# A change to a kernel

A Trainium2 kernel in raw Bass. Each change is traced through the code before it is run; then its result is given, and at the end why.

## The inputs

From the reference program:

~~~python
D_MODEL = 1024
BATCH = 1
SEQ = 1024
DEPTH = 1
DEC_BATCH = 8
DEC_SEQ = 16
PAST_LEN = 512
CHUNK = 64
HEAD_DIM = 64
A_HEADS = 8
A_KV_HEADS = 2
A_GROUP = A_HEADS // A_KV_HEADS
WINDOW = 128
WINDOW_CHUNKS = WINDOW // CHUNK
B_HEADS = 4
B_VDIM = 2 * HEAD_DIM
N_MEM = 256
X_HEADS = 4
X_HEAD_DIM = D_MODEL // X_HEADS
D_FF = 4 * D_MODEL
ROPE_THETA = 10000.0
EPS = 1e-6
Q_BLOCK = 128
A_Q = A_HEADS * HEAD_DIM
A_KV = A_KV_HEADS * HEAD_DIM
B_QK = B_HEADS * 2 * HEAD_DIM
B_V = B_HEADS * B_VDIM
D_IN = A_Q + 2 * A_KV + 2 * B_QK + B_V
D_MIX = A_Q + B_V
kernel_name = "hybrid_swa_sink_diffattn_stream_step"
_drawn_inputs = setup_inputs
def setup_inputs(seed: int = 0) -> dict:
    key = jax.random.key(seed)
    ks = jax.random.split(key, 32)
    f32 = jnp.float32
    nrm = lambda k, shape, scale: jax.random.normal(k, shape, f32) * scale
    gain = lambda k, shape: 1.0 + 0.02 * jax.random.normal(k, shape, f32)
    return {
        "x_prompt": nrm(ks[0], (BATCH, SEQ, D_MODEL), 1.0),
        "x_sample": nrm(ks[1], (DEC_BATCH, DEC_SEQ, D_MODEL), 1.0),
        "cache_swa_k": nrm(ks[2], (DEPTH, DEC_BATCH, WINDOW, A_KV_HEADS, HEAD_DIM), 1.0),
        "cache_swa_v": nrm(ks[3], (DEPTH, DEC_BATCH, WINDOW, A_KV_HEADS, HEAD_DIM), 1.0),
        "cache_diff_k": nrm(ks[4], (DEPTH, DEC_BATCH, PAST_LEN, B_HEADS, 2, HEAD_DIM), 1.0),
        "cache_diff_v": nrm(ks[5], (DEPTH, DEC_BATCH, PAST_LEN, B_HEADS, B_VDIM), 1.0),
        "cache_mem_k": nrm(ks[6], (DEPTH, DEC_BATCH, N_MEM, X_HEADS, X_HEAD_DIM), 1.0),
        "cache_mem_v": nrm(ks[7], (DEPTH, DEC_BATCH, N_MEM, X_HEADS, X_HEAD_DIM), 1.0),
        "mem_prompt": nrm(ks[8], (BATCH, N_MEM, D_MODEL), 1.0),
        "g_attn": gain(ks[9], (DEPTH, D_MODEL)),
        "w_in": nrm(ks[10], (DEPTH, D_MODEL, D_IN), D_MODEL ** -0.5),
        "a_sinks": nrm(ks[11], (DEPTH, A_HEADS), 1.0),
        "lam_q1": nrm(ks[12], (DEPTH, HEAD_DIM), 0.1),
        "lam_k1": nrm(ks[13], (DEPTH, HEAD_DIM), 0.1),
        "lam_q2": nrm(ks[14], (DEPTH, HEAD_DIM), 0.1),
        "lam_k2": nrm(ks[15], (DEPTH, HEAD_DIM), 0.1),
        "g_subln": gain(ks[16], (DEPTH, B_VDIM)),
        "w_out": nrm(ks[17], (DEPTH, D_MIX, D_MODEL), D_MIX ** -0.5),
        "g_mem": gain(ks[18], (DEPTH, D_MODEL)),
        "w_xkv": nrm(ks[19], (DEPTH, D_MODEL, 2 * D_MODEL), D_MODEL ** -0.5),
        "g_cross": gain(ks[20], (DEPTH, D_MODEL)),
        "w_xq": nrm(ks[21], (DEPTH, D_MODEL, D_MODEL), D_MODEL ** -0.5),
        "w_xo": nrm(ks[22], (DEPTH, D_MODEL, D_MODEL), D_MODEL ** -0.5),
        "g_mlp": gain(ks[23], (DEPTH, D_MODEL)),
        "w_up": nrm(ks[24], (DEPTH, D_MODEL, D_FF), D_MODEL ** -0.5),
        "w_down": nrm(ks[25], (DEPTH, D_FF, D_MODEL), D_FF ** -0.5),
        "g_final": gain(ks[26], (D_MODEL,)),
    }
def setup_inputs(seed=0):
    import zlib
    import numpy as np
    out = dict(_drawn_inputs(seed))
    spreads = {}
    factors = {'g_attn': 2.848,
     'a_sinks': 8.0,
     'lam_q2': 8.0,
     'g_subln': 5.172,
     'g_mem': 2.902,
     'g_cross': 8.0,
     'g_mlp': 3.461,
     'g_final': 2.788}
    for name, (base, spread) in spreads.items():
        noise = np.random.default_rng([zlib.crc32(name.encode()), seed]).standard_normal(out[name].shape)
        drawn = base * np.exp(spread * noise) if base else spread * noise
        out[name] = __import__('jax').numpy.asarray(drawn.astype(out[name].dtype))
    for name, factor in factors.items():
        out[name] = (out[name] * factor).astype(out[name].dtype)
    return out
~~~

## The kernel

This version passes the check below. Parts that the changes do not touch are left out, as marked.

~~~python
from contextlib import ExitStack
import concourse.bass as bass
from concourse import mybir
F32 = mybir.dt.float32
F32R = mybir.dt.float32r
ALU = mybir.AluOpType
ACT = mybir.ActivationFunctionType
AX = mybir.AxisListType
P = 128
D = 1024
KD = D // P
SEQ, DECB, DECS = 1024, 8, 16
PT = SEQ // P
TT = PT + 1
TOK = TT * P
# ... lines 16 to 18 left out
MT = NMEM // P
UC = 256
# ... lines 21 to 34 left out
CROSSS = [("crosss", pr, 0) for pr in range(DECB // 2)]
MIXED = [s for n, c in enumerate(CROSS) for s in ([c, CROSSS[n // 4]] if n % 4 == 1 else [c])]
HEADS_1 = DIFF[:2 * PT]
BANDED = SWA[:4] + SWAS + SWA[4:]
# ... lines 39 to 41 left out
STEPS = HEADS_1 + BANDED + HEADS_2 + MIXED
I_BAND = len(HEADS_1)
I_D2 = I_BAND + len(BANDED)
I_X = I_D2 + len(HEADS_2)
I_END = len(STEPS)
STEP_NO = {s: i for i, s in enumerate(STEPS)}
# ... lines 48 to 50 left out
HALVES = {"swa": 2, "swas": 1, "diff": 2, "diffs": 1, "cross": 1, "crosss": 1}
# ... lines 52 to 63 left out
H_AT = running(HALVES[s[0]] for s in STEPS)
# ... lines 65 to 73 left out
PREP[I_BAND + 2].append((("q_swa", PT), 7))
for _t in range(2, PT):
# ... lines 76 to 79 left out
PREP[I_D2] += [(("q8", 0), 7), (("k8", 0), 7)]
for _g in range(4):
    PREP[I_D2 + 2].append((("mem", _g), 7))
for _b in range(DECB):
    for _g in range(4):
        PREP[STEP_NO[DIFFS[_b]] - 2 + _g // 2].append((("kc_diff", 4 * _b + _g), 7))
PREP[I_LAST + 4].append((("mix8", 0), 7))
for _m in range(DECB + 1):
    for _g in range(4):
        _i = -2 if _m < 3 else STEP_NO[CROSSS[(_m - 3) // 2]] + (4 * ((_m - 3) % 2) + _g) // 2
        PREP[_i].append((("k_x", 4 * _m + _g), 2 + _g % 2))
_ORDER = [*range(I_X), -2, *range(I_X, I_END)]
PREP_LIST = [(i, what, bank) for i in _ORDER for what, bank in PREP[i]]
PREP_NO = {what: n for n, (_, what, _) in enumerate(PREP_LIST)}
UNIT_ORDER = [7, 5, 3, 2, 0, 1, 8, 6, 4]
Q_BESIDE, Q_KV, Q_OUT = 3 * TT, 9 * TT, 9 * TT + 8 * MT
def _dealt():
# ... lines 97 to 100 left out
    beside, q = {i: () for i in range(I_X + 2)}, Q_BESIDE
# ... lines 102 to 104 left out
        q += n
    assert q == Q_KV, q
    for i in KV_BESIDE:
        beside[i] = (*beside[i], q)
# ... lines 109 to 115 stand in the diff
I_KV_DONE = BESIDE_AT[Q_OUT - 1]
def beside_bank(q):
    i = BESIDE_AT[q]
    if i < I_BAND:
        return 1 + 2 * (q % 2) if STEPS[i][2] < 4 else 7
    if i < I_D2:
# ... lines 122 to 127 left out
def build(nc, a, o):
    ctx = ExitStack()
    with ctx:
# ... lines 131 to 136 left out
        def region(*sets):
            out = []
            for n, tensors in enumerate(sets):
                guards = [nc.sbuf_tensor(*t) for t in tensors]
                if n < len(sets) - 1:
                    out.append([whole(g.__enter__()) for g in guards])
                    for g in reversed(guards):
                        g.__exit__(None, None, None)
                else:
                    out.append([whole(ctx.enter_context(g)) for g in guards])
            return out
# ... lines 148 to 155 left out
        def passing(stack, name, shape, dt=F32):
            return whole(stack.enter_context(nc.sbuf_tensor(name, shape, dt)))
        w_raw = sb("w_raw", [P, 2, UE])
        w_hi = sb("w_hi", [P, 2, UE], F32R)
        w_lo = sb("w_lo", [P, 2, UE], F32R)
        (hv_a,), (kc_swa, vc_swa), (head_raw,), (scaled,) = region(
            [("head_v01", [P, 2, PT, P], F32)],
            [("kc_swa", [P, DECB, P], F32), ("vc_swa", [P, DECB, P], F32)],
            [("head_raw", [P, 2, PT, P], F32)], [("scaled", [P, 2, D], F32)])
        gain = sb("gain", [P, D])
# ... lines 166 to 190 left out
        orstd = sb("orstd", [P, 4, 4])
        osum8 = sb("osum8", [P, DECB])
        ovar8 = sb("ovar8", [P, DECB])
# ... lines 194 to 204 stand in the diff
            ostage = passing(attn, "ostage", [P, 4, 256])
            with ExitStack() as early:
                x_in = passing(early, "x_in", [P, 4, D])
            probs = passing(attn, "probs", [P, 2, 2048])
            turned = passing(attn, "turned", [P, 2, 1024])
            with ExitStack() as band:
                rope_tab = passing(band, "rope_tab", [P, TT * 96])
                rope_a = passing(band, "rope_a", [P, UC])
                rope_b = passing(band, "rope_b", [P, UC])
                with ExitStack() as pair:
                    heads_a = passing(pair, "heads_a", [P, 2, 4, SEQ], F32R)
                with ExitStack() as keys:
                    k_raw_swa = passing(keys, "k_raw_swa", [P, TT, P])
                ktc_swa = passing(band, "ktc_swa", [P, DECB, P])
                between = passing(band, "between", [P, TT * P - DECB * P])
                q_raw = passing(band, "q_raw", [P, 2, 512])
                kt_swa = passing(band, "kt_swa", [P, TOK])
                apart = passing(band, "apart", [P, 4 * SEQ - 2 * TOK - 1024])
                qt_swa = passing(band, "qt_swa", [P, 2, 4, P])
                v_swa = passing(band, "v_swa", [P, TT, P])
                vn_swa = passing(band, "vn_swa", [P, DECB, P])
                zs = passing(band, "zs", [P, DECB, P])
            with ExitStack() as full:
# ... lines 228 to 233 stand in the diff
            [("qx_stage", [P, 4, CH], F32)],
            [("p_x", [P, 2, 512], F32), ("pt_x", [P, 2, 512], F32), ("zx", [P, KD, DECB, 32], F32),
             ("oc", [P, 2, 256], F32)],
            [("sq", [P, 2, GF, CH], F32), ("hid_hi", [P, 2, GF, CH], F32R), ("hid_lo", [P, 2, GF, CH], F32R)])
        (v_x, kt_x, v_x2), (h,) = region(
            [("v_x", [P, 2, MT, D], F32), ("kt_x", [P, 2, KD, NMEM], F32), ("v_x2", [P, D], F32)],
            [("h", [P, TT, D], F32)])
        ktc_diff = [ktc_b[:, p] for p in range(2)]
        q8, k8 = qk8[:, 0, :], qk8[:, 1, :]
        memx = vc_diff[:, :, :].rearrange("p (m a) n -> p m (a n)", m=MT)
        memsc = ktc_b[:, 1].rearrange("p (m a) n -> p m (a n)", m=MT)
        gain_mem = mix8[:, :]
        head_q, head_k = head_raw[:, 0], head_raw[:, 1]
        head_v = [hv_a[:, 0], hv_a[:, 1], hv_b[:, 0], hv_b[:, 1]]
        head_set = [heads_a[:, 0], heads_a[:, 1], heads_b, heads_g]
        q_hi, q_lo, k_hi, k_lo = ([t[:, n, :] for t in head_set] for n in range(4))
        mix_t = gain[:, 0:512].rearrange("p (k t) -> p k t", k=4)
        o8 = [half[:, 512:1024].rearrange("p (b d) -> p b d", b=4)[:, b, :] for half in (gain, mix8) for b in range(4)]
        o8_rows = [half[:, 512:1024].rearrange("p (b d) -> p b d", b=4) for half in (gain, mix8)]
        kraws = [w_raw[:, n, :].rearrange("p (t n) -> p t n", t=MT) for n in range(2)]
        free_hi, free_lo = x_hi[:, :], x_lo[:, :]
        def v_mem(m, kb):
            if m == 0:
                return v_x[:, 0, kb, :]
            return (v_x[:, 1, kb, :], free_hi[:, kb * D:(kb + 1) * D], (v_x2, gain)[kb][:, :])[(m - 1) % 3]
# ... lines 259 to 267 left out
        qx = [scaled[:, p, :].rearrange("p (k t) -> p k t", k=KD) for p in range(2)]
        banks = ctx.enter_context(nc.psum_tensor("banks", [P, 8 * 512], F32))
        ps = [banks[:, 512 * i:512 * i + 512] for i in range(8)]
# ... lines 271 to 276 left out
        s_whi = sem("s_whi")
        s_wlo = sem("s_wlo")
# ... lines 279 to 286 left out
        s_xhi = sem("s_xhi")
        s_xt = sem("s_xt")
        s_gemm = sem("s_gemm")
        s_evac = sem("s_evac")
        s_rope = sem("s_rope")
        s_store = [sem(f"s_store{i}") for i in range(4)]
        s_cache = sem("s_cache")
        s_h = sem("s_h")
        s_h1 = sem("s_h1")
        s_h_mid = sem("s_h_mid")
        s_h_late = sem("s_h_late")
# ... lines 298 to 322 left out
        s_prep = sem("s_prep")
        s_prepev = sem("s_prepev")
        s_headhi = sem("s_headhi")
        s_sc = sem("s_sc")
# ... lines 327 to 340 left out
        s_out = sem("s_out")
# ... lines 342 to 348 left out
        s_mix8d = sem("s_mix8d")
# ... lines 350 to 364 left out
        Q_IN, Q_XQ = 0, Q_OUT + 4 * TT
        Q_XO = Q_XQ + 24
        Q_END = Q_XO + 4 * TT
        F_N1, F_MIX, F_N2, F_N3, F_FIN = 0, 9, 18, 27, 36
# ... lines 369 to 415 left out
        sk_s = o["swa_k_sample"].rearrange("l b s h d -> (l b) s (h d)")
        sv_s = o["swa_v_sample"].rearrange("l b s h d -> (l b) s (h d)")
        def stores(q):
# ... lines 419 to 422 left out
            if q >= Q_KV:
                c, t = divmod(q - Q_KV, MT)
                dst = mem_k if c < 4 else mem_v
# ... lines 426 to 444 left out
            dst = p_dst[rows] if t < PT else s_dst
# ... lines 446 to 476 left out
        def scores_before(i, j):
            first = I_X if i >= I_X else 0
# ... lines 479 to 503 left out
        def out_bank(i):
            if i >= I_X:
                return ps[6 + i % 2]
            return ps[6][:, 0:256]
# ... lines 508 to 511 left out
        PHASES = ((None, 0, I_X), (-2, I_X, I_END))
        block = ctx.enter_context(nc.Block())
        @block.sync
        def _(sp):
            def load_unit(u):
                if u >= 2:
                    sp.wait_ge(s_wlo, u - 1)
                sp.dma_start(w_raw[:, u % 2, :].rearrange("p (k n) -> p k n", k=KD), units[u])\
                    .then_inc(s_raw[u % 2], 16)
            def load_tile(f, src):
                if f >= 4:
                    sp.wait_ge(s_xs, f - 3)
                sp.dma_start(x_in[:, f % 4, :], src).then_inc(s_x[f % 4], 16)
            def load_gain(name):
                g = a[name] if name == "g_final" else a[name][0]
                sp.dma_start(gain[:, :], g.partition_broadcast(P)).then_inc(s_gain, 16)
            def x_tile(t):
                return x_prompt[t * P:(t + 1) * P, :] if t < PT else x_sample
            def load_constants():
# ... lines 531 to 533 left out
                    sp.dma_start(lam_in[:, n, :], a[name][0].partition_broadcast(P)).then_inc(s_const, 16)
                sp.dma_start(sink[:, :], a["a_sinks"][0].partition_broadcast(P)).then_inc(s_const, 16)
                sp.dma_start(sink_row[:, :], a["a_sinks"][0].unsqueeze(1).to_broadcast([8, DECS])).then_inc(s_const, 16)
                sp.dma_start(subln[:, :], a["g_subln"][0].partition_broadcast(P)).then_inc(s_const, 16)
# ... lines 538 to 545 stand in the diff
            load_tile(4, x_tile(4))
            load_unit(1)
            for t in range(5, TT):
                load_tile(t, x_tile(t))
# ... lines 550 to 559 left out
            def load_stream_keys(b, half):
                if b >= 1:
                    sp.wait_ge(s_prep, PREP_NO[("kc_diff", 4 * b - 4 + 2 * half + 1)] + 1)
                rows = slice(2 * half * P, 2 * half * P + 2 * P)
                sp.dma_start(kc_diff[:, 2 * half:2 * half + 2, :],
                             a["cache_diff_k"][0, b, rows].rearrange("(t p) h c d -> p t (h c d)", p=P))\
                    .then_inc(s_kd[half], 16)
            def load_stream_values(b):
# ... lines 568 to 571 left out
                sp.dma_start(vc_diff, a["cache_diff_v"][0, b].rearrange("(t p) h d -> p t (h d)", p=P))\
                    .then_inc(s_vd, 16)
                sp.dma_start(vn_diff[0:DECS], dv_s[b * DECS:(b + 1) * DECS, :]).then_inc(s_vd, 16)
            def load_head_queries_keys(hd):
# ... lines 576 to 580 left out
                for dst, src in ((head_q, q_diff_d[0:SEQ, cs]), (head_k, dk_p[:, cs])):
                    sp.dma_start(dst, src.rearrange("(t p) n -> p t n", p=P)).then_inc(s_head_in[hd % 2], 16)
# ... lines 583 to 585 left out
            sp.wait_ge(s_tr, 2 * F_MIX)
# ... lines 587 to 589 left out
            sp.wait_ge(s_av, PT)
            wait_stored(3)
            sp.dma_start(k_raw_swa, kv_swa_d[:, 0:P].rearrange("(t p) n -> p t n", p=P)).then_inc(s_kv_in, 16)
            sp.dma_start(kc_swa, a["cache_swa_k"].rearrange("l b s h d -> s (l b) (h d)")).then_inc(s_kv_in, 16)
# ... lines 594 to 596 left out
            sp.wait_ge(s_sc, H_AT[I_BAND])
            sp.dma_start(v_swa, kv_swa_d[:, P:2 * P].rearrange("(t p) n -> p t n", p=P)).then_inc(s_v_in, 16)
            sp.dma_start(vn_swa[0:DECS], kv_swa_d[SEQ:TOK, P:2 * P].rearrange("(b q) n -> q b n", q=DECS))\
# ... lines 600 to 602 left out
            sp.dma_start(vc_swa, a["cache_swa_v"].rearrange("l b s h d -> s (l b) (h d)")).then_inc(s_swa_in, 16)
            for n in range(3, 8):
                load_band_queries(n)
            sp.wait_ge(s_gemm, Q_KV)
# ... lines 607 to 618 left out
            load_head_values(3, s_head_in)
            load_head_queries_keys(3)
            for b in range(DECB):
                if b + 1 < DECB:
# ... lines 623 to 631 stand in the diff
                    i = STEP_NO[("diff", 3, t)]
                    sp.wait_ge(s_ostore[slot_of(i)], 16 * (ostore_no[i] // 4 + 1))
# ... lines 634 to 649 stand in the diff
            sp.dma_start(h1_d.rearrange("(t p) n -> p t n", p=P), h[:, :, :]).then_inc(s_h1, 16)
            def load_memory_keys(m):
                if m >= 3:
                    sp.wait_ge(s_prep, PREP_NO[("k_x", 4 * (m - 2) + 3)] + 1)
                src = mem_k if m == 0 else a["cache_mem_k"][0, m - 1].rearrange("s h d -> s (h d)")
                for kb in range(MT):
                    sp.dma_start(k_raw(m, kb), src[kb * P:(kb + 1) * P, :]).then_inc(sem_of(s_kx, m)[0], 16)
            def load_memory_values(m):
# ... lines 658 to 661 left out
                src = mem_v if m == 0 else a["cache_mem_v"][0, m - 1].rearrange("s h d -> s (h d)")
                for kb in range(MT):
                    sp.dma_start(v_mem(m, kb), src[kb * P:(kb + 1) * P, :]).then_inc(sem_of(s_vx, m)[0], 16)
            def load_queries(t):
# ... lines 666 to 668 left out
                if n > 2:
                    sp.wait_ge(s_sc, H_AT[STEP_NO[("cross", t - 2, 1)] + 1])
                sp.dma_start(qx[n % 2], qx_d[:, t * P:(t + 1) * P].rearrange("(k p) t -> p k t", p=P))\
                    .then_inc(s_qx[n % 2], 16)
            load_unit(U_XQ + 2)
# ... lines 674 to 678 left out
            load_unit(U_XQ + 3)
            load_unit(U_XO)
# ... lines 681 to 686 left out
            sp.wait_ge(s_gemm, Q_XO)
# ... lines 688 to 707 left out
            for t in range(TT):
                sp.dma_start(h[:, t, :], h1_d[t * P:(t + 1) * P, :]).then_inc(s_hback[t], 16)
                if t == 1:
                    load_unit(U_XO + 1)
            load_gain("g_mlp")
            for u in range(U_XO + 2, U_MLP):
                load_unit(u)
# ... lines 715 to 731 left out
            load_gain("g_final")
            for t in range(TT):
                sp.wait_ge(s_y, t + 1)
                dst = y_prompt[t * P:(t + 1) * P, :] if t < PT else y_sample
                sp.dma_start(dst, h[:, t, :]).then_inc(s_yd[t % 2], 16)
            sp.wait_ge(s_yd[0], 16 * 5)
            sp.wait_ge(s_yd[1], 16 * 4)
        @block.gpsimd
# ... lines 740 to 748 stand in the diff
                pool.tensor_scalar(rstd[:, n:n + 1], sumsq[:, n:n + 1], 1.0 / D, EPS, ALU.mult, ALU.add).then_inc(s_var, 1)
                pool.wait_ge(s_var, n + 1)
                pool.tensor_tensor(rstd[:, n:n + 1], rstd[:, n:n + 1], mhalf[:, 0:1], ALU.pow).then_inc(s_rstd, 1)
            def store(q):
                pool.wait_ge(s_evac, q + 1)
                src = stage if q < Q_XQ else qx_stage
                for dst, part in stores(q):
                    staged = src[:, q % 4, part]
                    if len(dst.shape) == 3 and dst.shape[0] == P:
                        staged = staged.rearrange("p (g d) -> p g d", d=HD)
                    pool.dma_start(dst, staged).then_inc(s_store[q % 4], 16)
            for t in range(TT):
                rsqrt(F_N1 + t)
                if t >= 2:
# ... lines 763 to 768 stand in the diff
                pool.tensor_scalar(rstd[:, cs], sumsq[:, cs], 1.0 / D, EPS, ALU.mult, ALU.add).then_inc(s_mvar, 1)
                pool.wait_ge(s_mvar, 1)
                pool.tensor_tensor(rstd[:, cs], rstd[:, cs], mhalf[:, 0:MT], ALU.pow).then_inc(s_mrstd, 1)
# ... lines 772 to 780 left out
            def store_heads(i):
                kind, x, y = STEPS[i]
                pool.wait_ge(s_out, i + 1)
                k = slot_of(i)
                if kind == "swa":
                    dst = mix_d[x * P:(x + 1) * P, 0:512].rearrange("p (v j d) -> p v j d", v=2, j=2)[:, :, y, :]
                    pool.dma_start(dst, ostage[:, k, :].rearrange("p (v d) -> p v d", v=2)).then_inc(s_ostore[k], 16)
                    return
                dst = mix_d[y * P:(y + 1) * P, 512 + x * P:512 + (x + 1) * P]
                pool.dma_start(dst, ostage[:, k, 0:dst.shape[1]]).then_inc(s_ostore[k], 16)
            for i in range(I_X + 3):
                if i == I_BAND + 1:
                    pool.wait_ge(s_sc, H_AT[I_BAND])
                    pool.memset(zs, 0.0).then_inc(s_zero, 1)
                if i == I_D2 - 2:
                    pool.wait_ge(s_gemm, Q_KV)
                    pool.memset(zd, 0.0).then_inc(s_zero, 1)
                if i == I_D2 + 1:
# ... lines 799 to 804 left out
                if i == I_LAST + 7:
                    pool.wait_ge(s_prepev, PREP_NO[("mix8", 0)] + 1)
                    pool.dma_start(mix_d[SEQ:TOK, 0:512], mix8[:, 0:512]).then_inc(s_mix8d, 16)
                    pool.wait_ge(s_mix8, 1)
                    for hd in range(4):
                        dst = mix_d[SEQ:TOK, 512 + hd * P:512 + (hd + 1) * P].rearrange("(h b q) d -> h q b d", h=2, q=DECS)
                        for n in range(2):
                            pool.dma_start(dst[n], o8_rows[n][32 * hd:32 * hd + DECS]).then_inc(s_mix8d, 16)
# ... lines 813 to 826 left out
            pool.wait_ge(s_cache, 32)
# ... lines 828 to 830 left out
        def _(act):
            def copy(out, in_, **kw):
                return nc.scalar.activation(out, in_, ACT.Copy, **kw)
            def split_hi(u):
                act.wait_ge(s_raw[u % 2], 16 * (u // 2 + 1))
                if u >= 2:
                    act.wait_ge(s_gemm, last_step(u - 2) + 1)
                copy(w_hi[:, wslot(u), :], w_raw[:, u % 2, :]).then_inc(s_whi, 1)
            def square(f):
                n = norm_no(f)
                if f < F_MIX:
# ... lines 842 to 846 left out
                nc.scalar.activation(scaled[:, f % 2, :], feed_source(f), ACT.Square,
                                     accum_out=sumsq[:, n:n + 1]).then_inc(s_sq, 1)
            def turned_hi(f, tok):
                for j in range(2):
# ... lines 851 to 857 stand in the diff
                    .then_inc(s_raw[u % 2], 16)
            def roped_hi(q):
                n = roped_turn(q)
                if n is not None:
                    act.wait_ge(s_rt, n + 1)
                    copy(roped_sets(n)[0], roped_out(n), scale=1.0 if n < PT else HD ** -0.5).then_inc(s_rthi, 1)
# ... lines 864 to 892 left out
            def prep_out(n):
                what, k = PREP_LIST[n][1]
                src = ps[PREP_LIST[n][2]]
# ... lines 896 to 914 left out
                elif what == "head":
                    hd, g = divmod(k, 4)
                    dst = (q_hi if g < 2 else k_hi)[hd]
# ... lines 918 to 939 left out
            def turned_out(i):
                kind, x, y = STEPS[i]
                dst = turned[:, i % 2, :] if i < I_X else pt_x[:, i % 2, :]
                if i >= 2:
                    act.wait_ge(s_av, i - 1)
                for g in range(turn_groups(STEPS[i])):
                    n = G_AT[i] + g
                    src = ps[4 + n % 2]
# ... lines 948 to 962 left out
            def exps(i, between):
# ... lines 964 to 966 left out
                for j in range(HALVES[kind]):
                    s, p = score_parts(i, j), prob_parts(i, j)
                    act.wait_ge(s_negmax, H_AT[i] + j + 1)
# ... lines 970 to 981 left out
            def out_act(i):
# ... lines 983 to 987 left out
                if kind == "cross":
                    act.wait_ge(s_av, i + 1)
                    copy(xt_hi[:, 4 * y:4 * y + 4, x * P:(x + 1) * P],
                         out_bank(i).rearrange("p (k t) -> p k t", k=4)).then_inc(s_ohi, 1)
                if kind == "crosss":
                    act.wait_ge(s_oct, x + 1)
                    copy(sample_columns(xt_hi, x), turned_back(i)).then_inc(s_ohi, 1)
            def attention(before, first, end):
                for what, _ in PREP.get(before, ()):
                    prep_out(PREP_NO[what])
                for i in range(first, end + 3):
                    if first == 0 and i == I_LAST + 5:
                        act.wait_ge(s_out, I_LAST + 1)
                        act.wait_ge(s_prepev, PREP_NO[("mix8", 0)] + 1)
# ... lines 1002 to 1006 left out
                    def outputs():
                        if first <= i - 2 < end and STEPS[i - 2][0] != "crosss":
                            out_act(i - 2)
                    if first <= i - 3 < end and STEPS[i - 3][0] == "crosss":
                        out_act(i - 3)
                    if first <= i - 2 < end:
# ... lines 1013 to 1019 left out
                    else:
                        outputs()
                    if i == I_D2:
                        mem_squares()
                    for q in BESIDE.get(i, ()) if first == 0 else ():
                        if q in UNIT_AT:
                            unit_begun(UNIT_AT[q])
                    if i == I_KV_DONE:
                        unit_begun(U_OUT)
            attention(*PHASES[0])
# ... lines 1030 to 1036 stand in the diff
            split_hi(U_XQ)
            def norm_beside(feed, end):
                for t in range(TT):
                    act.wait_ge(s_evac, end - TT + t + 1)
# ... lines 1041 to 1048 left out
            act.wait_ge(s_gemm, Q_XO)
# ... lines 1050 to 1060 left out
            def hidden_hi(ci, parity, free):
# ... lines 1062 to 1064 left out
                for b in range(GF):
                    act.wait_ge(s_up, ci * 2 + (b + 1))
                    nc.scalar.activation(sq[:, parity, b, :], ps[2 * parity + b][:, 0:CH], ACT.Relu).then_inc(s_relu, 1)
# ... lines 1068 to 1082 left out
            split_up_hi(0, 0, (s_gemm, last_step(U_MLP - 2) + 1))
            norm_beside(F_N3, Q_END)
            split_down_hi(0, (s_gemm, Q_END))
            hidden_hi(0, 0, None)
            hidden_hi(1, 1, None)
            split_up_hi(1, 1, (s_gemm, Q_END))
# ... lines 1089 to 1096 left out
        def _(dve):
# ... lines 1098 to 1107 left out
            def scale(f, gains):
# ... lines 1109 to 1111 left out
                V.scalar_tensor_tensor(scaled[:, f % 2, :], feed_source(f), rstd[:, n:n + 1], gain[:, :],
                                       ALU.mult, ALU.mult).then_inc(s_xs, 1)
            def turned_lo(f, tok):
                for j in range(2):
# ... lines 1116 to 1122 stand in the diff
            def finish_projection(q):
                bank = bank_of(q)
                dve.wait_ge(s_gemm, q + 1)
                if q >= 4:
# ... lines 1127 to 1131 left out
                if not n:
                    V.tensor_copy(stage[:, q % 4, :], bank[:, 0:UC]).then_inc(s_evac, 1)
# ... lines 1134 to 1140 left out
                dve.wait_ge(s_evac, q)
# ... lines 1142 to 1148 left out
                V.tensor_tensor(stage[:, q % 4, 0:n], ra, rb, ALU.add).then_inc(s_evac, 1)
            def add_residual(q, first):
                c, t = divmod(q - first, TT)
                dst = h[:, t, c * UC:(c + 1) * UC]
                dve.wait_ge(s_gemm, q + 1)
                V.tensor_tensor(dst, dst, ps[q % 4][:, 0:UC], ALU.add).then_inc(s_evac, 1)
            def stage_cross_queries(q):
                dve.wait_ge(s_gemm, q + 1)
                if q >= Q_XQ + 4:
                    dve.wait_ge(s_store[q % 4], store_goal[q - 4])
                V.tensor_scalar(qx_stage[:, q % 4, :], ps[q % 4][:, 0:CH], NMEM ** -0.5, None, ALU.mult).then_inc(s_evac, 1)
# ... lines 1160 to 1212 left out
            def row_max(i, parts):
                kind, x, y = STEPS[i]
                for j in parts:
                    s = score_parts(i, j)
                    dve.wait_ge(s_sc, H_AT[i] + j + 1)
# ... lines 1218 to 1263 left out
            def out_dve(i):
# ... lines 1265 to 1278 left out
                elif kind == "swas":
                    for kv in range(2):
                        for par in range(2):
                            src = bank[64 * kv:64 * kv + 64, 0:P].rearrange("p (j r q) -> p j r q", r=2, q=DECS)
# ... lines 1283 to 1287 left out
                else:
                    dve.wait_ge(s_ohi, i - I_X + 1)
                    if kind == "cross":
                        src = bank.rearrange("p (k t) -> p k t", k=4)
# ... lines 1292 to 1296 left out
                last.then_inc(s_out, 1)
# ... lines 1298 to 1309 left out
            def head_low(n):
                k = PREP_LIST[n][1][1]
                hd, g = divmod(k, 4)
                src = ps[PREP_LIST[n][2]]
                cs = slice(512 * (g % 2), 512 * (g % 2) + 512)
                dve.wait_ge(s_headhi, k - 8 + 1)
                if g < 2:
                    V.scalar_tensor_tensor(q_lo[hd][:, cs], src, HD ** -0.5, q_hi[hd][:, cs].bitcast(F32),
                                           ALU.mult, ALU.subtract).then_inc(s_prepev, 1)
                else:
                    V.tensor_tensor(k_lo[hd][:, cs], src, k_hi[hd][:, cs].bitcast(F32),
                                    ALU.subtract).then_inc(s_prepev, 1)
            def attention(before, first, end):
                for i in range(first, end + 3):
                    if first == 0 and i == I_LAST + 6:
# ... lines 1325 to 1329 left out
                    if i == first == I_X:
                        row(V.memset(zx[:, :, :, :], 0.0))
                        dve.wait_ge(s_qx[0], 16)
                        src = qx[0].rearrange("p k (b r q) -> p k b r q", r=2, q=DECS)
                        for r in range(2):
                            V.tensor_copy(zx[:, :, r::2, 16 * r:16 * r + 16], src[:, :, :, r, :]).then_inc(s_zx, 1)
# ... lines 1336 to 1338 left out
                    if first <= i - 3 < end:
                        out_dve(i - 3)
                    if first <= i - 1 < end:
# ... lines 1342 to 1346 left out
                                head_low(PREP_NO[what])
                            if what[0] == "mem":
                                mem_low(PREP_NO[what])
                    if i == I_D2 + 1:
                        scale_mem()
                    for q in BESIDE.get(i, ()) if first == 0 else ():
                        finish_beside(q)
                    if i == I_KV_DONE:
                        split_lo(U_OUT + 1)
                    if first <= i - 2 < end and STEPS[i - 2][0] == "crosss":
                        own_stream(i - 2)
            attention(*PHASES[0])
            dve.wait_ge(s_h, 16 * 3)
            for t in range(TT):
                if t == 4:
                    dve.wait_ge(s_h_mid, 16 * 3)
                if t == 7:
                    dve.wait_ge(s_h_late, 16 * 3)
                turned_lo(F_MIX + t, t * P)
                if t >= 1:
                    add_residual(Q_OUT + t - 1, Q_OUT)
# ... lines 1368 to 1372 left out
            for q in range(Q_OUT + TT - 1, Q_XQ):
                add_residual(q, Q_OUT)
                c, t = divmod(q - Q_OUT, TT)
# ... lines 1376 to 1422 left out
            def add_down(ci, odd, c, after=None):
                for d in range(6):
                    t, half = 3 * c + d // 2, d % 2
                    dst = h[:, t, 512 * half:512 * half + 512]
                    dve.wait_ge(s_down, ci * 6 + (d + 1))
                    V.tensor_tensor(dst, dst, ps[4 + (6 * (3 * odd + c) + d) % 4], ALU.add).then_inc(s_hadd, 1)
# ... lines 1429 to 1458 left out
                final_scale(t)
        @block.tensor
        def _(pe):
# ... lines 1462 to 1467 stand in the diff
                    pe.wait_ge(s_xs, norm_no(f) + 1)
                for j in range(2):
                    n = 2 * f + j
                    if n >= 4:
# ... lines 1472 to 1478 stand in the diff
                out = bank_of(q)
                if (q < Q_BESIDE or q >= Q_OUT) and q > 3:
                    pe.wait_ge(s_evac, q - 3)
# ... lines 1482 to 1486 left out
                last.then_inc(s_gemm, 1)
            def project_beside(q):
# ... lines 1489 to 1492 left out
                if q >= Q_BESIDE:
                    before = beside_before_on_bank(q)
                    if before is not None:
                        pe.wait_ge(s_evac, before + 1)
                    scored = halves_on(beside_bank(q), min(BESIDE_AT[q], I_X - 1))
# ... lines 1498 to 1503 left out
                if q < Q_KV:
                    project(q, u, xt_hi, xt_lo, t * P)
# ... lines 1506 to 1535 left out
            def turn_roped(q):
# ... lines 1537 to 1539 left out
                pe.wait_ge(s_evac, q + 1)
# ... lines 1541 to 1549 left out
            def prep(n):
# ... lines 1551 to 1554 left out
                if b == 7 and on_bank_7:
                    pe.wait_ge(s_evac, on_bank_7[-1] + 1)
# ... lines 1557 to 1580 left out
                elif what == "mix8":
                    pe.wait_ge(s_out, I_LAST + 1)
# ... lines 1583 to 1603 left out
            def scores(i):
                kind, x, y = STEPS[i]
                if i == 0:
                    pe.wait_ge(s_evac, Q_BESIDE)
                if i == I_BAND:
                    pe.wait_ge(s_prepev, PREP_NO[("kc_swa", 1)] + 1)
                if kind == "swas":
                    pe.wait_ge(s_prepev, PREP_NO[("q_swa", PT)] + 1)
                if kind == "swa" and y == 0:
                    pe.wait_ge(s_prepev, PREP_NO[("q_swa", x)] + 1)
                if kind == "diff" and x == 0:
                    pe.wait_ge(s_rtlo, PT + y + 1)
                if kind == "diff" and x >= 2 and y == 0:
                    pe.wait_ge(s_prepev, PREP_NO[("head", 4 * x + 3)] + 1)
                if kind == "diffs":
                    pe.wait_ge(s_prepev, PREP_NO[("kc_diff", 4 * x + 3)] + 1)
# ... lines 1620 to 1626 left out
                if kind == "swa":
                    first = max(x - 1, 0)
                    for v in range(2):
# ... lines 1630 to 1632 left out
                        if beside_on(i, v) is not None:
                            pe.wait_ge(s_evac, beside_on(i, v))
                    for g in range(2):
                        for v in range(2):
# ... lines 1637 to 1639 left out
                            if g == 1:
                                last.then_inc(s_sc, 1)
                    return
                if kind == "diff":
                    for j in range(2):
# ... lines 1645 to 1647 left out
                        if beside_on(i, j) is not None:
                            pe.wait_ge(s_evac, beside_on(i, j))
                    n, ts = (y + 1) * P, slice(y * P, (y + 1) * P)
                    for k0 in range(0, n, 512):
                        k1 = min(n, k0 + 512)
                        for m, (q, k) in enumerate(((q_hi[x], k_hi[x]), (q_lo[x], k_hi[x]), (q_hi[x], k_lo[x]))):
                            for j in range(2):
# ... lines 1655 to 1657 left out
                                if m == 2 and k1 == n:
                                    last.then_inc(s_sc, 1)
                    return
                for j in range(HALVES[kind]):
# ... lines 1662 to 1665 left out
                    if beside_on(i, j) is not None:
                        pe.wait_ge(s_evac, beside_on(i, j))
# ... lines 1668 to 1692 left out
                    last.then_inc(s_sc, 1)
            def turn_probs(i):
                kind, x, y = STEPS[i]
                pe.wait_ge(s_comb, i + 1)
                if i == 0:
                    pe.wait_ge(s_rtlo, 2 * PT)
# ... lines 1699 to 1721 left out
            def values(i):
                kind, x, y = STEPS[i]
                pe.wait_ge(s_at, G_AT[i + 1])
                if i < I_X:
                    if i >= 1:
                        pe.wait_ge(s_out, i)
                else:
                    pe.wait_ge(s_out, i - 1)
                out = out_bank(i)
                pt = turned[:, i % 2, :] if i < I_X else pt_x[:, i % 2, :]
                if kind == "swa":
                    pe.wait_ge(s_v_in, 16)
                    kbs = [1] if x == 0 else [0, 1]
                    for g in range(4):
                        v = g // 2
                        for kb in kbs:
                            blk = g if x == 0 else 2 * g + kb
# ... lines 1739 to 1784 left out
            def turn_back(i):
# ... lines 1786 to 1788 left out
                for db in range(2):
                    last = tr(out[:, db * P:(db + 1) * P], oc[:, x % 2, db * P:(db + 1) * P], ident[:, :])
                last.then_inc(s_oct, 1)
            def attention(before, first, end):
                for what, _ in PREP.get(before, ()):
                    prep(PREP_NO[what])
                for i in range(first, end + 2):
                    beside = BESIDE.get(i, ()) if first == 0 else ()
# ... lines 1797 to 1799 left out
                    if first <= i - 3 < end and STEPS[i - 3][0] == "crosss":
# ... lines 1801 to 1806 left out
                    if first <= i - 2 < end:
# ... lines 1808 to 1811 left out
                    for q in beside[len(at_scores):2]:
                        project_beside(q)
                    if first <= i - 1 < end:
                        turn_probs(i - 1)
# ... lines 1816 to 1823 stand in the diff
                pe.wait_ge(s_wlo, U_XQ + c + 1)
                for r in range(6):
                    q = Q_XQ + 6 * c + r
                    tok, b = (r // 2) * CH, r % 2
                    if c == 0 and b == 0:
                        pe.wait_ge(s_xt, 2 * (F_N2 + 3 * (r // 2) + 3))
                    pe.wait_ge(s_evac, q - 3)
                    features(ps[q % 4][:, 0:CH], wview(w_hi, U_XQ + c)[:, :, b * P:(b + 1) * P],
                             wview(w_lo, U_XQ + c)[:, :, b * P:(b + 1) * P], tok, s_gemm)
                    if c == 0 and r < 2:
                        turn(F_N2 + 7 + r)
            pe.wait_ge(s_evac, Q_XO)
            attention(*PHASES[1])
            pe.wait_ge(s_out, I_END)
            project_all(Q_XO, U_XO, 4, None, F_N3)
            def up(ci, parity, s, c, used):
                for b in range(GF):
# ... lines 1841 to 1844 left out
                    features(ps[2 * parity + b][:, 0:CH], hi, lo, c * CH, s_up)
            def down(ci, parity, odd, c, used):
                pe.wait_ge(s_hid, ci * 2 + 2)
                hi, lo = (w[:, :].rearrange("p (k n) -> p k n", k=GF) for w in (w3_hi, w3_lo))
                for d in range(6):
# ... lines 1850 to 1852 left out
                    out = ps[4 + (6 * (3 * odd + c) + d) % 4]
# ... lines 1854 to 1868 left out
            pe.wait_ge(s_evac, Q_END)
# ... lines 1870 to 1924 left out
~~~

## The check

Each version is built for the chip and then run in the instruction-level simulator with its race detector on. The run must end, and the outputs must be finite and agree with the reference within bounds. A version can fail by a data race, a semaphore race, a deadlock, NaN or inf, wrong values, a read of memory that it has not written, or a refusal by the build. The simulator fills memory that was never written with NaN and refuses most reads of bytes that still belong to an earlier tile.

## Change 1, to the kernel above

~~~diff
--- before.py
+++ after.py
@@ -109,7 +109,7 @@
         q += 1
     assert q == Q_OUT
     return beside
-KV_BESIDE = [I_D2 + _i for _i in (5, 7, 8, 9, 10, 12, 13, 14, 16, 17, 18, 19, 20, 21, 22, 23)]
+KV_BESIDE = [I_D2 + _i for _i in (5, 7, 8, 9, 10, 12, 13, 14, 16, 17, 18, 19, 21, 23, 24, 25)]
 BESIDE = _dealt()
 BESIDE_AT = {q: i for i, qs in BESIDE.items() for q in qs}
 I_IN_DONE = BESIDE_AT[Q_KV - 1]
@@ -194,11 +194,11 @@
         orstd8 = sb("orstd8", [P, DECB])
         oscale = sb("oscale", [P, 4])
         junk = sb("junk", [P, P])
-        (vc_diff, kc_diff, ktc_b, vn_diff, zd, kt8, qk8, heads_b, hv_b, mix8), (xt_hi, xt_lo) = region(
+        (vc_diff, kc_diff, ktc_b, vn_diff, zd, kt8, qk8, heads_b, hv_b), (xt_hi, xt_lo) = region(
             [("vc_diff", [P, 4, 512], F32),
              ("kc_diff", [P, 4, 512], F32), ("ktc_diff", [P, 2, 4, 512], F32), ("vn_diff", [P, 512], F32),
              ("zd", [P, DECB, 4, 32], F32), ("kt8", [P, 4, P], F32), ("qk8", [P, 2, 512], F32), ("heads_b", [P, 4, SEQ], F32R),
-             ("head_v", [P, 2, PT, P], F32), ("mix8", [P, D], F32)],
+             ("head_v", [P, 2, PT, P], F32)],
             [("xt_hi", [P, KD, TOK], F32R), ("xt_lo", [P, KD, TOK], F32R)])
         with ExitStack() as attn:
             stage = passing(attn, "stage", [P, 4, UC])
@@ -228,6 +228,7 @@
                 xm_hi = passing(full, "xm_hi", [P, KD, NMEM], F32R)
                 xm_lo = passing(full, "xm_lo", [P, KD, NMEM], F32R)
                 heads_g = passing(full, "heads_g", [P, 4, SEQ], F32R)
+                mix8 = passing(full, "mix8", [P, D])
         (x_hi, x_lo), (w3_hi, w3_lo) = region([("x_hi", [P, UE], F32), ("x_lo", [P, UE], F32)],
                                              [("w3_hi", [P, UE], F32R), ("w3_lo", [P, UE], F32R)])
         (qx_stage,), (p_x, pt_x, zx, oc), (sq, hid_hi, hid_lo) = region(
@@ -538,8 +539,8 @@
             sp.dma_start(ident[:, :], a["c_ident"]).then_inc(s_ident, 16)
             load_tile(0, x_tile(0))
             load_gain("g_attn")
+            load_unit(0)
             load_tile(1, x_tile(1))
-            load_unit(0)
             for t in range(2, 4):
                 load_tile(t, x_tile(t))
             sp.dma_start(rope_tab[:, :], a["c_rope"]).then_inc(s_const, 16)
@@ -623,9 +624,6 @@
                     load_stream_keys(b + 1, 0)
                     load_stream_keys(b + 1, 1)
                 load_stream_values(b)
-            sp.wait_ge(s_gemm, Q_OUT)
-            for t in range(3):
-                sp.dma_start(h[:, t, :], x_tile(t)).then_inc(s_h, 16)
             def load_mix(t):
                 f = F_MIX + t
                 if t < PT:
@@ -634,16 +632,25 @@
                 if t >= 2:
                     sp.wait_ge(s_tr, 2 * (f - 1))
                 sp.dma_start(scaled[:, f % 2, :], mix_d[t * P:(t + 1) * P, :]).then_inc(s_mix[f % 2], 16)
-            sp.wait_ge(s_mix8d, 16 * 9)
-            load_gain("g_cross")
             sp.wait_ge(s_prep, PREP_NO[("head", 15)] + 1)
             load_mix(0)
             load_mix(1)
-            sp.wait_ge(s_out, I_X)
-            for t in range(3, TT):
-                sp.dma_start(h[:, t, :], x_tile(t)).then_inc(s_h_mid if t < 6 else s_h_late, 16)
-            for t in range(2, TT):
+            sp.wait_ge(s_gemm, Q_OUT)
+            for t in range(3):
+                sp.dma_start(h[:, t, :], x_tile(t)).then_inc(s_h, 16)
+            load_mix(2)
+            load_mix(3)
+            sp.wait_ge(s_sc, H_AT[I_X])
+            for t in range(3, 6):
+                sp.dma_start(h[:, t, :], x_tile(t)).then_inc(s_h_mid, 16)
+            load_mix(4)
+            load_mix(5)
+            sp.wait_ge(s_mix8d, 16 * 9)
+            for t in range(6, TT):
+                sp.dma_start(h[:, t, :], x_tile(t)).then_inc(s_h_late, 16)
+            for t in range(6, TT):
                 load_mix(t)
+            load_gain("g_cross")
             load_unit(U_XQ)
             load_unit(U_XQ + 1)
             sp.wait_ge(s_evac, Q_XQ)
@@ -740,9 +747,6 @@
         def _(pool):
             pool.memset(mhalf[:, :], -0.5).then_inc(s_mhalf, 1)
             pool.wait_ge(s_mhalf, 1)
-            for dst, src in ((sk_s, "cache_swa_k"), (sv_s, "cache_swa_v")):
-                old = a[src].rearrange("l b s h d -> (l b) s (h d)")
-                pool.dma_start(dst[:, 0:P - DECS, :], old[:, DECS:P, :]).then_inc(s_cache, 16)
             def rsqrt(f):
                 n = norm_no(f)
                 pool.wait_ge(s_sq, n + 1)
@@ -763,6 +767,9 @@
                     store(Q_IN + t - 2)
             for q in range(Q_IN + TT - 2, Q_BESIDE):
                 store(q)
+            for dst, src in ((sk_s, "cache_swa_k"), (sv_s, "cache_swa_v")):
+                old = a[src].rearrange("l b s h d -> (l b) s (h d)")
+                pool.dma_start(dst[:, 0:P - DECS, :], old[:, DECS:P, :]).then_inc(s_cache, 16)
             def rsqrt_mem():
                 cs = slice(mem_no(0), mem_no(MT))
                 pool.wait_ge(s_msq, MT)
@@ -851,7 +858,7 @@
                     n = 2 * f + j
                     act.wait_ge(s_tr, n + 1)
                     copy(xt_hi[:, 4 * j:4 * j + 4, tok:tok + P],
-                         ps[4 + n % 4].rearrange("p (k t) -> p k t", k=4)).then_inc(s_xhi, 1)
+                         ps[4 + (n + 2) % 4].rearrange("p (k t) -> p k t", k=4)).then_inc(s_xhi, 1)
             def load_next(u):
                 act.wait_ge(s_wlo, u - 1)
                 act.dma_start(w_raw[:, u % 2, :].rearrange("p (k n) -> p k n", k=KD), units[u])\
@@ -1030,7 +1037,6 @@
             for t in range(TT):
                 if t == 0:
                     act.wait_ge(s_av, I_X)
-                    act.wait_ge(s_mix8d, 16 * 9)
                 turned_hi(F_MIX + t, t * P)
             unit_begun(U_OUT + 1)
             split_hi(U_OUT + 3)
@@ -1116,7 +1122,7 @@
                     n = 2 * f + j
                     dve.wait_ge(s_xhi, n + 1)
                     V.tensor_tensor(xt_lo[:, 4 * j:4 * j + 4, tok:tok + P],
-                                    ps[4 + n % 4].rearrange("p (k t) -> p k t", k=4),
+                                    ps[4 + (n + 2) % 4].rearrange("p (k t) -> p k t", k=4),
                                     xt_hi[:, 4 * j:4 * j + 4, tok:tok + P].bitcast(F32),
                                     ALU.subtract).then_inc(s_xt, 1)
             rope_steps = [0]
@@ -1462,6 +1468,9 @@
             mm = nc.tensor.matmul
             tr = nc.tensor.transpose
             def turn(f):
+                if f == F_MIX + 1:
+                    pe.wait_ge(s_evac, Q_OUT)
+                    pe.wait_ge(s_out, I_X)
                 if F_MIX <= f < F_N2:
                     pe.wait_ge(s_mix[f % 2], 16 * ((f - F_MIX) // 2 + 1))
                 else:
@@ -1472,7 +1481,7 @@
                         pe.wait_ge(s_xt, n - 3)
                     for k in range(4):
                         blk = 4 * j + k
-                        last = tr(ps[4 + n % 4][:, k * P:(k + 1) * P], scaled[:, f % 2, blk * P:(blk + 1) * P],
+                        last = tr(ps[4 + (n + 2) % 4][:, k * P:(k + 1) * P], scaled[:, f % 2, blk * P:(blk + 1) * P],
                                   ident[:, :])
                     last.then_inc(s_tr, 1)
             def project(q, u, x_hi_t, x_lo_t, tok):
@@ -1816,8 +1825,6 @@
                     for q in beside[2:]:
                         project_beside(q)
             attention(*PHASES[0])
-            pe.wait_ge(s_evac, Q_OUT)
-            pe.wait_ge(s_out, I_X)
             pe.wait_ge(s_at, G_AT[I_X])
             project_all(Q_OUT, U_OUT, 4, F_MIX, F_N2)
             for c in range(4):
~~~

### Trace

1. The diff, hunk by hunk.
 - `KV_BESIDE`: the last four offsets 20,21,22,23 become 21,23,24,25. This touches `BESIDE_AT` and `I_KV_DONE`.
 - `mix8` leaves the region shared with `xt_hi`/`xt_lo` and becomes a `full` tensor after `heads_g`.
 - SP start: `load_unit(0)` goes before `load_tile(1)`.
 - SP middle: `load_mix(0..5)`, the three groups of `h` loads, the `s_mix8d` wait and `load_gain("g_cross")` are reordered. One wait becomes `s_sc >= H_AT[I_X]`.
 - Pool: two cache DMAs move after the first stores.
 - `turn`, `turned_hi`, `turned_lo`: bank `4 + n % 4` becomes `4 + (n + 2) % 4`.
 - ACT: the `s_mix8d` wait before `turned_hi(F_MIX)` is removed.
 - PE: the `s_evac Q_OUT` and `s_out I_X` waits move from before `project_all` into `turn(F_MIX + 1)`.

2. KV_BESIDE. The list still holds 16 entries, matching Q_OUT − Q_KV = 8·MT = 16. The exact `HEADS_2` is left out; 16 diff plus 8 stream steps would give I_X = I_D2 + 24, so the last unit falls at I_X + 1. Is that index still served? `beside` has keys `range(I_X + 2)`. PE runs `range(first, end + 2)`, so I_X + 1 is its last trip. ACT and DVE run to I_X + 2. `project_beside` clamps with `min(BESIDE_AT[q], I_X - 1)`. The Pool loop is `range(I_X + 3)`, though its KV store lines are left out.

3. Could ACT at I_X + 1 block on `unit_begun(U_OUT)`? `split_hi(U_OUT + 1)` would wait for `last_step(U_OUT - 1) + 1` = Q_OUT, which PE supplies in its own trip I_X + 1. There PE also needs `values(I_X - 1)`: `s_at` from ACT and `s_out` I_X − 1 from DVE. ACT's step i−2 work is printed above `if i == I_KV_DONE`, and DVE's `out_dve(i - 3)` stands before `finish_beside`. No cycle shows in these lines.

4. mix8, old place. Bytes per partition of the first set without it: 8192+8192+16384+2048+4096+2048+4096+16384+8192 = 69632. `xt_hi` and `xt_lo` take 2·8·1152·4 = 73728. So the old `mix8` was the last 4096 bytes of `xt_lo`; the region keeps its 73728, set by the last set.

5. mix8, new place, counting from the start of `attn`. `stage` 4096, `ostage` 4096, `probs` 16384, `turned` 8192 give 32768. Then `xm_hi` ends at 40960, `xm_lo` at 49152, `heads_g` at 65536, `mix8` at 69632. The `band` stack is longer: 32768+3456+2048 = 38272, then `ktc_swa` to 42368, `between` 42880, `q_raw` 46976, `kt_swa` 51584, `apart` 54656, `qt_swa` 58752, `v_swa` 63360, `vn_swa` 67456, `zs` 71552. No space is added. `mix8` now shares bytes with `vn_swa`, `zs` and the tail of `heads_a`.

6. Is `gain_mem = mix8` loaded while those live? That DMA line is left out. Its old bytes were in `xt_lo`, which `project(q, u, xt_hi, xt_lo, ...)` reads for every q < Q_KV, so a version that passes has to hold the load until `s_gemm` reaches Q_KV. The first swas step is at I_BAND + 4 and its values at I_BAND + 6. Of the 54 beside units, `beside_bank` suggests that some fit into `HEADS_1` and the rest run into the band, and Pool's Q_KV wait at I_D2 − 2 agrees. The Trainium skill's TensorE page says matmuls start and complete in program order, so Q_KV counts after the reads of `zs` and `vn_swa`. `heads_a` was last read before the band.

7. The `h` loads against this map. `x_hi`/`x_lo` take 16384 and the next region 18432 (4096+4096+8192+2048, with CH = 384 and GF = 2), so `h` starts at 34816, 4096 a tile.
 - h0–h2: 34816–47104, inside `xm`. Projections up to Q_OUT read that, and SP waits `s_gemm` Q_OUT.
 - h3–h5: 47104–59392, the end of `xm_lo` and `heads_g`. The same SP queue has passed Q_OUT, and `s_sc >= H_AT[I_X]` closes the reads of `heads_g` by `scores`.
 - h6–h8: 59392–71680, `heads_g` and `mix8`. `s_mix8d >= 16 * 9` stands directly before. The count is 1 DMA of `mix8[:, 0:512]` plus 4·2 of `o8_rows` = 9, and only the full count is waited on.
 Earlier loads therefore never touch `mix8`.

8. `load_mix(0)` and `(1)` now run before Q_OUT. `scaled` shares bytes with `head_raw`; the wait `PREP_NO[("head", 15)] + 1` is kept in front. Source rows: `s_ostore[slot_of(i)]` for `("diff", 3, t)` is waited on. Head 2 of that row comes at least eight steps sooner, and its slot has been reused by then. Row 8 needs `mix8` and the stream outputs: `load_mix(8)` stands after the `s_mix8d` wait.

9. Deadlock through SP? `load_mix(2)` waits `s_tr` 20, which is `turn(9)`. `load_mix(3)` waits 22, `turn(10)`, whose added waits are `s_evac Q_OUT` and `s_out I_X`; neither needs a later SP load. h3–h5 are issued next. DVE waits `s_h_mid` at t = 4, after adding only h0–h2. `load_mix(4)` waits 24, `turn(11)`; `load_mix(5)` waits 26, `turn(12)`. Then h6–h8 are issued, and DVE wants `s_h_late` at t = 7, whose residual is h6. Totals 16·3 match for all three semaphores. The last trip, `load_mix(8)`, waits 32, `turn(15)`, free of row 8.

10. `load_gain("g_cross")` overwrites `gain`, holding `mix_t` and four `o8` blocks. The `s_mix8d` wait still precedes it on SP.

11. Turn banks. f = 9: n = 18, 19 give banks 4 and 5. Is anything of attention still there? `turned_out` reads `ps[4 + n % 2]`, and `pe.wait_ge(s_at, G_AT[I_X])` remains before `project_all`. f = 10: n = 20, 21 give banks 6 and 7, the output bank and a prep or beside bank. There the moved `s_out I_X` and `s_evac Q_OUT` waits apply. With the old rotation f = 9 would have used 6 and 7, so both edits belong together. Writer and both readers carry the same formula.

12. Does `project` for Q_OUT (bank 97 % 4 = 1) precede those moved waits? The body of `project_all` is left out. Even so, its operand needs `turned_lo(F_MIX)`, which DVE issues after its whole attention loop and all KV evacuations, and `project` waits `s_evac` q−3. The score reads lie behind `s_comb` and `s_at`.

13. The rotation elsewhere. n and n−4 still share a bank, guarded by `s_xt` n−3. f = 27: n = 54 now takes bank 4; `values` waited `s_at` for every step and `s_out I_END` stands before. f = 35: n = 70, 71 take banks 4 and 5, the first `down` banks; `s_hid` needs DVE work placed after `turned_lo`. The whole issue order there is left out.

14. ACT's removed wait. `turned_hi(F_MIX)` writes `xt_hi` columns 0–127 over `vc_diff` and its neighbours; `s_av >= I_X` remains. `mix8` and `gain` are not in those bytes, so the Pool DMAs do not meet these writes.

15. Small moves. `load_unit(0)` has no wait and only increments `s_raw[0]`. The cache DMAs write rows 0:112 of the sample caches, still counted by `pool.wait_ge(s_cache, 32)` at the end.

16. Weighing: no printed line leads to a failure. The riskiest new access is the h6–h8 load over `mix8`, closed by `sp.wait_ge(s_mix8d, 16 * 9)`; next is `gain_mem` over `zs`, closed by inference through Q_KV. Remaining doubt lies in the left-out store and beside-bank lines at I_X + 1. The forecast is a pass.

Verdict before the run: it passes the check (chance of passing: 80 in 100).

### Result

The version failed with a data race.

~~~text
RaceCondition: Single-core race (core 0)
READ(w_raw) without proper synchronization with prior op WRITE(w_raw) that updates s_kx0 to 48, but this READ only waited on s_kx0 >= 32. The prior op is SDMA packets on HWDGE queue of SP (qSPDynamicHW) engines 0,1,2,3,4,5,6,7,8,9,10,11,12,13,14,15 (#122 on engine 0).
Prior Instruction I-267 :  SP DMACopy wait:S[s_prep]>=69 out=[dt.float32@w_raw_set:[[4096, 128], [1, 1024]]] in=[dt.float32@in_cache_mem_k_set+524288:[[1024, 128], [1, 1024]]] queue=qSPDynamicHW mode=Copy oob_is_err=True cce_op=AluOpType.bypass single_packet=False ant_dge_precooked=True  update:S[s_kx0]+=16
Current Instruction I-4972 : DVE TensorTensor wait:S[s_whi]>=19 out=[dt.float32r@w_lo_set:[[4096, 128], [1, 2048]]] in=[dt.float32@w_raw_set:[[4096, 128], [1, 2048]], dt.float32@w_hi_set:[[4096, 128], [1, 2048]]] op=AluOpType.subtract  update:S[s_wlo]++1
~~~

## Trying a fix

The message sets SP's I-267, a memory-key load into `w_raw` waiting `s_prep` >= 69 and raising `s_kx0` to 48, against DVE's I-4972, a low split waiting `s_whi` >= 19 and knowing only `s_kx0` >= 32. With 9 + 8 units before the output weights, unit 18 is likely `U_OUT + 1`. The last offset in `KV_BESIDE` went from 23 to 25, so `I_KV_DONE` is likely `I_X + 1`. Phase 0 visits that index, and phase 1, starting at `I_X`, visits it again. The DVE line `if i == I_KV_DONE:` has no phase test, so `split_lo(U_OUT + 1)` repeats after memory keys replaced the weights. ACT's `unit_begun(U_OUT)` has the same slip. Both must run in phase 0 only; guarding them keeps the new schedule, which moving the offset back would lose.

~~~diff
--- before.py
+++ after.py
@@ -1032,5 +1032,5 @@
                         if q in UNIT_AT:
                             unit_begun(UNIT_AT[q])
-                    if i == I_KV_DONE:
+                    if first == 0 and i == I_KV_DONE:
                         unit_begun(U_OUT)
             attention(*PHASES[0])
@@ -1358,5 +1358,5 @@
                     for q in BESIDE.get(i, ()) if first == 0 else ():
                         finish_beside(q)
-                    if i == I_KV_DONE:
+                    if first == 0 and i == I_KV_DONE:
                         split_lo(U_OUT + 1)
                     if first <= i - 2 < end and STEPS[i - 2][0] == "crosss":
~~~

Phase 1 then issues no second split of an output unit, so the stale read of `w_raw` and the extra `s_wlo` increment disappear. Phase 0 still reaches `I_X + 1` on ACT and DVE, so each split runs once; no space changes. What remains is a fault that this race hid: the beside bank used at `I_X + 1`, the new place of `mix8`, or the turned banks, all resting partly on left-out lines. A pass is more likely than not. Chance of passing: 80 in 100.

The patched version passed the check.

The run confirms that running both actions in phase 0 only removes the race and exposes no other fault in the check; the patched version was not run on a chip. The guards cure the fault, add no wait and keep the new schedule. They were tested together, so neither is proven alone. `U_OUT` and the distance to `I_X` rest on left-out lines. The printed lines show no third place to mend.

## Why change 1 failed

Deciding rule, from the message: a read of bytes that a prior DMA writes must be ordered after that DMA's completion, here `s_kx0` at 48. A further wait alone would not mend this read, because it would then take memory keys for weights. Before the change the offset 23 put `I_KV_DONE` at `I_X - 1`, if `HEADS_2` holds 24 steps, and the second call of `attention` starts at `I_X`. That value alone kept the unguarded lines to one execution. A chip could be harmed too (not run): the repeat likely writes memory keys minus `w_hi` into a `w_lo` slot and adds a surplus `s_wlo` count, so later `s_wlo` waits can pass one unit early.

The trace in hindsight. Step 3 went wrong. Step 2 had the index right, "the last unit falls at I_X + 1", and step 3 quoted `if i == I_KV_DONE`, but asked only whether the first phase could block there. It assumed that the line runs once.

Printed code showed otherwise: `PHASES = ((None, 0, I_X), (-2, I_X, I_END))`, `for i in range(first, end + 3)`, and the neighbouring `if first == 0 else ()` that the test lacks. `kraws`, a set of views of `w_raw`, pointed to its second use, though the lines of `k_raw` are left out.

Step 3 also guessed that ACT's call does `split_hi(U_OUT + 1)`. The body of `unit_begun` is left out, so this is an inference, though DVE's `split_lo(U_OUT + 1)` at the same index fits it. Step 16's "no printed line leads to a failure" was false: it put the doubt at `I_X + 1` on left-out store and bank lines. Given the index that step 2 had inferred, the deciding loop and test were printed. The patched version differs in that test alone.

To carry over. When a change moves a loop index at which a one-time action fires, list every call of the loop whose range contains the new index, including epilogue trips that overlap the next phase, and check that the action still fires only once, by a phase guard where more than one call reaches the index.
